# A change to a kernel

A Trainium2 kernel in Tile for eight cores. Each change is traced through the code before it is run; then its result is given, and at the end why.

## The inputs

From the reference program:

~~~python
D_MODEL = 1024
BATCH = 1
SEQ = 1024
DEPTH = 1
ATTN_HEADS = 8
KV_HEADS = 2
HEAD_DIM = 64
ATTN_WIDTH = ATTN_HEADS * HEAD_DIM
KV_WIDTH = KV_HEADS * HEAD_DIM
CONV_CHANNELS = D_MODEL - ATTN_WIDTH
MIX_WIDTH = ATTN_WIDTH + CONV_CHANNELS
IN_WIDTH = ATTN_WIDTH + 2 * KV_WIDTH + 2 * CONV_CHANNELS
CONV_KERNEL = 31
WINDOW = 128
BLOCK = 128
ROPE_THETA = 10000.0
PEER_HEADS = 8
N_KEYS = 128
N_EXPERTS = N_KEYS * N_KEYS
PEER_QDIM = 256
PEER_TOPK = 16
PEER_BLOCK = 128
EPS = 1e-6
NEG = -1e30
kernel_name = "hymba_conformer_swa_peer_block"
_drawn_inputs = setup_float32
def setup_float32(seed: int = 0) -> dict:
    key = jax.random.key(0)
    ks = jax.random.split(key, 20)
    f32 = jnp.float32
    L = DEPTH
    def gain(k, n):
        return (1.0 + 0.02 * jax.random.normal(k, (L, n), f32))
    return {
        "x": jax.random.normal(ks[0], (BATCH, SEQ, D_MODEL), f32),
        "norm_mix_g": gain(ks[1], D_MODEL),
        "w_in": jax.random.normal(ks[2], (L, D_MODEL, IN_WIDTH), f32) * D_MODEL ** -0.5,
        "conv_w": jax.random.normal(ks[3], (L, CONV_KERNEL, CONV_CHANNELS), f32) * CONV_KERNEL ** -0.5,
        "conv_b": 0.02 * jax.random.normal(ks[4], (L, CONV_CHANNELS), f32),
        "conv_ln_g": gain(ks[5], CONV_CHANNELS),
        "conv_ln_b": 0.02 * jax.random.normal(ks[6], (L, CONV_CHANNELS), f32),
        "attn_sinks": 0.5 * jax.random.normal(ks[7], (L, ATTN_HEADS), f32),
        "attn_out_g": gain(ks[8], ATTN_WIDTH),
        "conv_out_g": gain(ks[9], CONV_CHANNELS),
        "w_out": jax.random.normal(ks[10], (L, MIX_WIDTH, D_MODEL), f32) * (0.5 * MIX_WIDTH ** -0.5),
        "norm_ffn_g": gain(ks[11], D_MODEL),
        "peer_w_q": jax.random.normal(ks[12], (L, D_MODEL, PEER_HEADS * PEER_QDIM), f32) * D_MODEL ** -0.5,
        "peer_sub_keys": jax.random.normal(ks[13], (L, PEER_HEADS, 2, N_KEYS, PEER_QDIM // 2), f32) * (PEER_QDIM // 2) ** -0.5,
        "peer_u": jax.random.normal(ks[14], (L, N_EXPERTS, D_MODEL), f32) * D_MODEL ** -0.5,
        "peer_v": jax.random.normal(ks[15], (L, N_EXPERTS, D_MODEL), f32) * 0.5,
        "final_norm_g": (1.0 + 0.02 * jax.random.normal(ks[16], (D_MODEL,), f32)),
    }
def setup_float32(seed=0):
    import zlib
    import numpy as np
    out = dict(_drawn_inputs(seed))
    spreads = {}
    factors = {'conv_ln_b': 2.792,
     'attn_sinks': 8.0,
     'attn_out_g': 2.986,
     'conv_out_g': 2.864,
     'final_norm_g': 2.86}
    for name, (base, spread) in spreads.items():
        noise = np.random.default_rng([zlib.crc32(name.encode()), seed]).standard_normal(out[name].shape)
        drawn = base * np.exp(spread * noise) if base else spread * noise
        out[name] = __import__('jax').numpy.asarray(drawn.astype(out[name].dtype))
    for name, factor in factors.items():
        out[name] = (out[name] * factor).astype(out[name].dtype)
    return out
def setup_inputs():
    return {k: jnp.asarray(v).astype(jnp.bfloat16) for k, v in setup_float32(0).items()}
~~~

## The kernel

This version passes the check below. Lines that stand in the diff are not repeated here, as marked.

~~~python
import numpy as np
import ml_dtypes
from concourse import mybir
import concourse.bass as bass
F32 = mybir.dt.float32
BF = mybir.dt.bfloat16
U32 = mybir.dt.uint32
I32 = mybir.dt.int32
AF = mybir.ActivationFunctionType
OP = mybir.AluOpType
AX = mybir.AxisListType
G8 = [list(range(8))]
EPS = 1e-6
P = 128
TB = 8
PT = 32
NP = 4
def input_shard_spec():
    s = (None, ("core_a", "core_b", "hbm"), None)
    return {"peer_u": s, "peer_v": s}
def _tables():
    half = 32
    inv = (np.float32(10000.0) ** (-np.arange(half, dtype=np.float32) / np.float32(half))).astype(np.float32)
    tab = np.zeros((8, P, 2 * 64 + 1), np.float32)
    mask = np.zeros((8, P, 256), np.float32)
    qi = np.arange(P)[:, None]
    kj = np.arange(256)[None]
    rel = qi + P - kj
    band = (rel >= 0) & (rel < 128)
    for c in range(8):
        for w in range(2):
            pos = np.maximum(np.arange(P) + (c - 1 + w) * P, 0).astype(np.float32)
            ang = pos[:, None] * inv[None]
            tab[c, :, w * 64:w * 64 + 32] = np.cos(ang)
            tab[c, :, w * 64 + 32:w * 64 + 64] = np.sin(ang)
        tab[c, :, 128] = 1.0 if c > 0 else 0.0
# ... lines 37 to 47 stand in the diff
    x = ins["x"][0]
    pers = tc.sbuf_pool(name="pers", bufs=1)
    pers_p = pers.__enter__()
    ps_cm = tc.psum_pool(name="ps", bufs=2)
    ps = ps_cm.__enter__()
    def mm():
        return ps.tile([P, 512], F32, tag="mm", name="mm")
    def tr(n=8):
        return ps.tile([P, n, P], BF, tag="tr", name="tr")
    def ac():
        return ps.tile([P, 512], F32, tag="ac", name="ac")
    def cv():
        return ps.tile([P, 512], F32, tag="cv", name="cv", bufs=1)
    def utp():
        return ps.tile([P, 8, P], BF, tag="ut", name="ut", bufs=1)
    ident = pers_p.tile([P, P], BF, name="ident")
    tab = pers_p.tile([P, 129], F32, name="tab")
    gcol = pers_p.tile([P, 24], F32, name="gcol")
    h = pers_p.tile([P, 1024], F32, name="h")
    uT = pers_p.tile([P, 8, 16, P], BF, name="uT")
# ... lines 68 to 74 stand in the diff
        GP.tensor_tensor(out=out, in0=t[:], in1=mhalf[:], op=OP.pow)
    mhalf = pers_p.tile([P, 1], F32, name="mhalf")
    GP.memset(mhalf[:], -0.5)
    v16 = pers_p.tile([P, 8, 2, 16], F32, name="v16")
    ix = pers_p.tile([P, 8, 2, 16], U32, name="ix")
    up_cm = tc.sbuf_pool(name="upool", bufs=1)
    UP = up_cm.__enter__()
    early_cm = tc.sbuf_pool(name="early", bufs=1)
    E = early_cm.__enter__()
    pid = SY.partition_id()
    x2 = E.tile([P, 2, 1024], BF, name="x2")
    SY.dma_start(out=x2[:, 1], in_=x[bass.ds(pid * P, P), :])
    SY.dma_start(out=x2[:, 0], in_=x[bass.ds(((pid + 7) % 8) * P, P), :])
    S.dma_start(out=ident[:], in_=ident_d[:, :])
    gr = E.tile([24, P], BF, name="gr")
    S.dma_start(out=gr[0:8], in_=ins["norm_mix_g"][0].rearrange("(a p) -> a p", p=P))
    S.dma_start(out=gr[8:12], in_=ins["attn_out_g"][0].rearrange("(a p) -> a p", p=P))
    S.dma_start(out=gr[12:16], in_=ins["conv_out_g"][0].rearrange("(a p) -> a p", p=P))
    S.dma_start(out=gr[16:24], in_=ins["norm_ffn_g"][0].rearrange("(a p) -> a p", p=P))
    cw = E.tile([32, 512], BF, name="cw")
    V.memset(cw[:], 0.0)
    S.dma_start(out=cw[0:31], in_=ins["conv_w"][0])
    sinkb = E.tile([P, 8], BF, name="sinkb")
    GP.dma_start(out=sinkb[:], in_=ins["attn_sinks"][0:1, :].broadcast_to([P, 8]))
    cb = E.tile([1, 512], BF, name="cb")
    GP.dma_start(out=cb[:], in_=ins["conv_b"][0:1, :])
    warm = pers_p.tile([P, 1], F32, name="warm")
    V.memset(warm[:], 0.0)
    S.activation(warm[:], warm[:], AF.Exp)
    win = pers_p.tile([P, 8, 2048], BF, tag="wA", name="win")
    winv = ins["w_in"][0].rearrange("(c p) n -> p c n", p=P)
    for j in range(4):
        SY.dma_start(out=win[:, 2 * j:2 * j + 2, 0:768], in_=winv[:, 2 * j:2 * j + 2, 0:768])
    SY.dma_start(out=tab[:], in_=tab_d[bass.ds(pid, 1), :, :].rearrange("o p f -> (o p) f"))
    for c in range(2):
        for s_ in range(2):
            o = 768 + s_ * 512 + c * 256
            SY.dma_start(out=win[:, :, o:o + 256], in_=winv[:, :, o:o + 256])
    maskt = E.tile([P, 256], BF, name="maskt")
    SY.dma_start(out=maskt[:], in_=mask_d[bass.ds(pid, 1), :, :].rearrange("o p f -> (o p) f"))
    kn = E.tile([P, 16, P], BF, name="kn")
    SY.dma_start(out=kn[:], in_=ins["peer_sub_keys"][0].rearrange("h p (a j) c -> (h p a) j c", j=16))
    unat = []
    uv = ins["peer_u"][0].rearrange("(c p) d -> p c d", p=P)
    def uload(j):
        un = UP.tile([P, 2, 1024], BF, tag="unat", name="unat", bufs=3)
        SY.dma_start(out=un[:], in_=uv[:, 2 * j:2 * j + 2])
        unat.append(un)
    wout = E.tile([P, 8, 1024], BF, name="wout")
    woutv = ins["w_out"][0].rearrange("(c p) n -> p c n", p=P)
    SY.dma_start(out=wout[:, 0:4], in_=woutv[:, 0:4])
    lng = E.tile([P, 512], BF, name="lng")
    SY.dma_start(out=lng[:], in_=ins["conv_ln_g"][0:1, :].broadcast_to([P, 512]))
    lnb = E.tile([P, 512], BF, name="lnb")
    SY.dma_start(out=lnb[:], in_=ins["conv_ln_b"][0:1, :].broadcast_to([P, 512]))
    SY.dma_start(out=wout[:, 4:8], in_=woutv[:, 4:8])
    uload(0)
    wq = pers_p.tile([P, 8, 2048], BF, tag="wA", name="wq")
    wqv = ins["peer_w_q"][0].rearrange("(c p) n -> p c n", p=P)
    for j in range(4):
# ... lines 135 to 143 stand in the diff
    xns = []
    for w in (1, 0):
        ss = E.tile([P, 1], F32, name="ss", tag="ss", bufs=4)
        sq = E.tile([P, 1024], BF, name="sq", tag="sq", bufs=2)
        S.activation(sq[:], x2[:, w], AF.Square, accum_out=ss[:])
        rs = E.tile([P, 1], F32, name="rs", tag="rs", bufs=4)
        pow_rstd(rs[:], ss[:], E, 1.0 / 1024, EPS)
        xn = E.tile([P, 1024], BF, name="xn", tag="xn", bufs=2)
        V.tensor_scalar(out=xn[:], in0=x2[:, w], scalar1=rs[:], scalar2=None, op0=OP.mult)
        xns.append(xn)
        if w == 1:
            gps = utp()
            T.transpose(gps[:, 0, 0:24], gr[:], ident[0:24, 0:24])
            for c in range(4):
                T.transpose(gps[:, 4 + c, 0:32], cw[:, c * P:(c + 1) * P], ident[0:32, 0:32])
            V.tensor_copy(gcol[:], gps[:, 0, 0:24])
            V.tensor_scalar(out=gcol[:, 12:16], in0=gcol[:, 12:16], scalar1=0.5, scalar2=None, op0=OP.mult)
            cwT = E.tile([P, 4, 32], BF, name="cwT")
            V.tensor_scalar(out=cwT[:], in0=gps[:, 4:8, 0:32], scalar1=0.5, scalar2=None, op0=OP.mult)
    tp1 = tr()
    for c in range(8):
        T.transpose(tp1[:, c], xns[0][:, c * P:(c + 1) * P], ident[:])
    V.tensor_tensor(out=hnT[:, :, P:256], in0=tp1[:], in1=gcol[:, 0:8].unsqueeze(2).broadcast_to([P, 8, P]), op=OP.mult)
    tp0 = tr()
    for c in range(8):
        T.transpose(tp0[:, c], xns[1][:, c * P:(c + 1) * P], ident[:])
    for c in range(8):
        S.activation(hnT[:, c, 0:P], tp0[:, c], AF.Copy, scale=gcol[:, c:c + 1])
    dg0 = E.tile([P, P, 32], BF, name="dg0", tag="dg", bufs=3)
    dg1 = E.tile([P, P, 32], BF, name="dg1", tag="dg", bufs=3)
    hv = hall[:].rearrange("p (z a) c t -> p z (a c t)", z=2).rearrange("p z (t j) -> p z t j", j=32)
# ... lines 175 to 180 stand in the diff
    ones1 = E.tile([1, P], BF, name="ones1")
    V.memset(ones1[:], 1.0)
    sinkf = E.tile([P, 8], F32, name="sinkf")
    V.tensor_copy(sinkf[:], sinkb[:])
    nsink = E.tile([P, 8], F32, name="nsink")
    V.tensor_scalar(out=nsink[:], in0=sinkf[:], scalar1=-1.0, scalar2=None, op0=OP.mult)
    qps = mm()
    for c in range(8):
        T.matmul(qps[:], lhsT=hnT[:, c, P:256], rhs=win[:, c, 0:512], start=(c == 0), stop=(c == 7))
    kvps = mm()
    for w in (1, 0):
        for c in range(8):
            T.matmul(kvps[:, w * 256:(w + 1) * 256], lhsT=hnT[:, c, w * P:(w + 1) * P], rhs=win[:, c, 512:768], start=(c == 0), stop=(c == 7))
    qr = E.tile([P, 4, 2, 64], BF, name="qr")
    t1 = E.tile([P, 16, 32], F32, name="t1", tag="t1")
    t2 = E.tile([P, 16, 32], F32, name="t2", tag="t2")
    q3 = qps[:].rearrange("p (g f) -> p g f", f=32)
    V.tensor_tensor(out=t1[:], in0=q3, in1=tab[:, 64:96].unsqueeze(1).broadcast_to([P, 16, 32]), op=OP.mult)
    V.tensor_tensor(out=t2[:], in0=q3, in1=tab[:, 96:128].unsqueeze(1).broadcast_to([P, 16, 32]), op=OP.mult)
    t1v = t1[:].rearrange("p (k j h) f -> p k j h f", k=2, j=4, h=2)
    t2v = t2[:].rearrange("p (k j h) f -> p k j h f", k=2, j=4, h=2)
    qrv = qr[:].rearrange("p j k (h f) -> p k j h f", h=2)
    V.tensor_tensor(out=qrv[:, :, :, 0], in0=t1v[:, :, :, 0], in1=t2v[:, :, :, 1], op=OP.subtract)
    V.tensor_tensor(out=qrv[:, :, :, 1], in0=t1v[:, :, :, 1], in1=t2v[:, :, :, 0], op=OP.add)
    kr = E.tile([P, 2, 2, 64], BF, name="kr")
    vv = E.tile([P, 2, P], BF, name="vv")
    kv4 = kvps[:].rearrange("p (w f) -> p w f", w=2)
    S.copy(vv[:], kv4[:, :, 128:256])
    k3 = kv4[:, :, 0:128].rearrange("p w (g f) -> p w g f", f=32)
    tabv = tab[:, 0:128].rearrange("p (w h f) -> p w h f", w=2, h=2)
    a1 = E.tile([P, 2, 4, 32], F32, name="a1", tag="t1")
    a2 = E.tile([P, 2, 4, 32], F32, name="a2", tag="t2")
    V.tensor_tensor(out=a1[:], in0=k3, in1=tabv[:, :, 0:1].broadcast_to([P, 2, 4, 32]), op=OP.mult)
    V.tensor_tensor(out=a2[:], in0=k3, in1=tabv[:, :, 1:2].broadcast_to([P, 2, 4, 32]), op=OP.mult)
    a1v = a1[:].rearrange("p w (k h) f -> p (w k) h f", h=2)
    a2v = a2[:].rearrange("p w (k h) f -> p (w k) h f", h=2)
    krv = kr[:].rearrange("p w k (h f) -> p (w k) h f", h=2)
    V.tensor_tensor(out=krv[:, :, 0], in0=a1v[:, :, 0], in1=a2v[:, :, 1], op=OP.subtract)
    V.tensor_tensor(out=krv[:, :, 1], in0=a1v[:, :, 1], in1=a2v[:, :, 0], op=OP.add)
    ut = E.tile([P, 4, 160], BF, name="ut")
    qkT = E.tile([P, 6, P], BF, name="qkT")
    for c in range(4):
        ab = ac()
        for s_ in range(2):
            for d in range(8):
                o = 768 + s_ * 512 + c * P
                T.matmul(ab[:, s_ * 160:(s_ + 1) * 160], lhsT=win[:, d, o:o + P], rhs=hnT[:, d, 96:256], start=(d == 0), stop=(d == 7))
        th = E.tile([P, 160], F32, name="th", tag="th", bufs=2)
        S.activation(th[:], ab[:, 160:320], AF.Tanh, scale=0.5)
        V.scalar_tensor_tensor(out=ut[:, c], in0=th[:], scalar=1.0, in1=ab[:, 0:160], op0=OP.add, op1=OP.mult)
        V.tensor_scalar(out=ut[:, c, 0:32], in0=ut[:, c, 0:32], scalar1=tab[:, 128:129], scalar2=None, op0=OP.mult)
        if c == 0:
            dgb(1)
        if c == 1:
            tp = tr()
            for j in range(4):
                T.transpose(tp[:, j], qr[:, j].rearrange("p k f -> p (k f)"), ident[:])
            for w in range(2):
                T.transpose(tp[:, 4 + w], kr[:, w].rearrange("p k f -> p (k f)"), ident[:])
            V.tensor_copy(qkT[:], tp[:, 0:6])
    cvp = cv()
    st = E.tile([P, 4, 6], F32, name="st")
    def conv(c):
        if c == 0:
            T.matmul(cvp[:], lhsT=ones1[:], rhs=cb[:], start=True, stop=False, skip_group_check=True)
        for j in range(31):
            T.matmul(cvp[:, c * P:(c + 1) * P], lhsT=ut[:, c, j + 2:j + 130], rhs=dgs[c][:, :, j], start=False, stop=(j == 30), skip_group_check=True)
    def utr(i1):
        tp = utp()
        for c in range(8):
            T.transpose(tp[:, c], unat[i1 // 2][:, i1 % 2, c * P:(c + 1) * P], ident[:])
        S.copy(uT[:, :, i1], tp[:])
    smax = E.tile([P, 8], F32, name="smax")
    negm = E.tile([P, 8], F32, name="negm")
    pr = E.tile([P, 8, 256], BF, name="pr")
    den = E.tile([P, 8], F32, name="den")
    prT = E.tile([P, 8, 2, P], BF, name="prT")
    def satt(g):
        k = g // 2
        sp = ac()[:].rearrange("p (j n) -> p j n", j=2)
        T.matmul(sp, lhsT=ident[:], rhs=maskt[:].unsqueeze(1).broadcast_to([P, 2, 256]), start=True, stop=False, skip_group_check=True)
        for j in range(2):
            T.matmul(sp[:, j], lhsT=qkT[k * 64:(k + 1) * 64, (g % 2) * 2 + j], rhs=qkT[k * 64:(k + 1) * 64, 4:6], start=False, stop=True, skip_group_check=True)
        hs = slice(2 * g, 2 * g + 2)
        V.tensor_reduce(out=smax[:, hs], in_=sp, axis=AX.X, op=OP.max)
        V.scalar_tensor_tensor(out=negm[:, hs], in0=smax[:, hs], scalar=-0.125, in1=nsink[:, hs], op0=OP.mult, op1=OP.min)
        for j in range(2):
            hh = 2 * g + j
            S.activation(pr[:, hh], sp[:, j], AF.Exp, bias=negm[:, hh:hh + 1], scale=0.125, accum_out=den[:, hh:hh + 1])
    def ptr(g):
        tp = tr()
        for i in range(8):
            hh, b = g * 4 + i // 2, i % 2
            T.transpose(tp[:, i], pr[:, hh, b * P:(b + 1) * P], ident[:])
        V.tensor_copy(prT[:, g * 4:g * 4 + 4].rearrange("p h b q -> p (h b) q"), tp[:])
    satt(0)
    satt(1)
    conv(0)
    satt(2)
    satt(3)
    es = E.tile([P, 8], F32, name="es")
    V.tensor_tensor(out=es[:], in0=sinkf[:], in1=negm[:], op=OP.add)
    S.activation(es[:], es[:], AF.Exp)
    V.tensor_tensor(out=den[:], in0=den[:], in1=es[:], op=OP.add)
# ... lines 285 to 344 stand in the diff
        V.tensor_tensor(out=zT[:, 2 * i:2 * i + 2], in0=tpz[:, 2 * i:2 * i + 2], in1=gcol[:, 12 + 2 * i:14 + 2 * i].unsqueeze(2).broadcast_to([P, 2, P]), op=OP.mult)
    rs2 = E.tile([P, 1], F32, name="rs2")
    sst = E.tile([P, 1], F32, name="sst")
# ... lines 348 to 367 stand in the diff
    pow_rstd(rsh[:], sth[:], E, 1.0 / 1024, EPS)
# ... lines 369 to 381 stand in the diff
        cc.wait_inc(r, inc, acquire=[hall[:]])
    early_cm.__exit__(None, None, None)
    qT = UP.tile([P, 16, P], BF, name="qT")
    def qproj(g):
        qp = mm()
        for i in range(4):
            n = g * 4 + i
            for c in range(8):
                T.matmul(qp[:, i * P:(i + 1) * P], lhsT=wq[:, c, n * P:(n + 1) * P], rhs=hn2T[:, c], start=(c == 0), stop=(c == 7))
        S.copy(qT[:, g * 4:g * 4 + 4], qp[:].rearrange("p (i t) -> p i t", i=4))
    def score(g):
        sc = ac()[:].rearrange("p (i k) -> p i k", i=4)
        for i in range(4):
            T.matmul(sc[:, i], lhsT=qT[:, g * 4 + i], rhs=keysT[:, g * 4 + i], start=True, stop=True)
        for i in range(4):
            n = g * 4 + i
            hh, pp = n // 2, n % 2
            va, vb = v16[:, hh, pp, 0:8], v16[:, hh, pp, 8:16]
            tmp = UP.tile([P, P], F32, name="tmp", tag="tmp", bufs=3)
            V.max(out=va, in_=sc[:, i])
            V.match_replace(out=tmp[:], in_to_replace=va, in_values=sc[:, i], imm_value=-3e38)
            V.max_index(out=ix[:, hh, pp, 0:8], in_max=va, in_values=sc[:, i])
# ... lines 404 to 410 stand in the diff
    qproj(2)
    score(1)
    utr(4)
    qproj(3)
    score(2)
    utr(5)
    score(3)
    ms.__exit__(None, None, None)
    for i1 in range(6, 16):
        utr(i1)
    up_cm.__exit__(None, None, None)
    late_cm = tc.sbuf_pool(name="late", bufs=1, reuse_waits="tile")
    L = late_cm.__enter__()
    gxs = [L.tile([P, 8, 16 * PT], BF, name="gx%d" % p) for p in range(NP)]
    iota = L.tile([P, P, TB], BF, name="iota")
    GP.iota(iota[:], pattern=[[1, P], [0, TB]], base=0, channel_multiplier=0, allow_small_or_imprecise_dtypes=True)
    vt = L.tile([P, 16, 1024], BF, name="vt")
    vvw = ins["peer_v"][0].rearrange("(c p) d -> p c d", p=P)
    for j in range(4):
        GP.dma_start(out=vt[:, 4 * j:4 * j + 4], in_=vvw[:, 4 * j:4 * j + 4])
    mid_cm = tc.sbuf_pool(name="mid", bufs=1, reuse_waits="tile")
    M = mid_cm.__enter__()
    iota16 = M.tile([P, 16, P], BF, name="iota16")
    GP.iota(iota16[:], pattern=[[1, 16], [0, P]], base=0, channel_multiplier=0, allow_small_or_imprecise_dtypes=True)
    ixb = M.tile([P, 8, 2, 16], BF, name="ixb")
    V.tensor_copy(ixb[:], ix[:])
    cand = M.tile([P, 8, 64], F32, name="cand")
    for (o, na, a0, nb) in ((0, 1, 0, 16), (16, 3, 1, 8), (40, 4, 4, 4), (56, 8, 8, 1)):
        V.tensor_tensor(
            out=cand[:, :, o:o + na * nb].rearrange("p h (a b) -> p h a b", a=na),
            in0=v16[:, :, 0, a0:a0 + na].unsqueeze(3).broadcast_to([P, 8, na, nb]),
            in1=v16[:, :, 1, 0:nb].unsqueeze(2).broadcast_to([P, 8, na, nb]), op=OP.add)
    best = M.tile([P, 8, 16], F32, name="best")
    pos = M.tile([P, 8, 16], U32, name="pos")
    for hh in range(8):
        tmp2 = M.tile([P, 64], F32, name="tmp2", tag="tmp2", bufs=3)
        V.max(out=best[:, hh, 0:8], in_=cand[:, hh])
        V.match_replace(out=tmp2[:], in_to_replace=best[:, hh, 0:8], in_values=cand[:, hh], imm_value=-3e38)
        V.max(out=best[:, hh, 8:16], in_=tmp2[:])
        V.max_index(out=pos[:, hh, 0:8], in_max=best[:, hh, 0:8], in_values=cand[:, hh])
        V.max_index(out=pos[:, hh, 8:16], in_max=best[:, hh, 8:16], in_values=tmp2[:])
    ge = M.tile([P, 8, 16], F32, name="ge")
    V.tensor_tensor(out=ge[:], in0=best[:], in1=best[:, :, 0:1].broadcast_to([P, 8, 16]), op=OP.subtract)
    S.activation(ge[:], ge[:], AF.Exp)
    gs = M.tile([P, 8], F32, name="gs")
    V.tensor_reduce(out=gs[:], in_=ge[:], axis=AX.X, op=OP.add)
    gr_ = M.tile([P, 8], F32, name="gr_")
    V.reciprocal(gr_[:], gs[:])
    gb = M.tile([P, 8, 16], BF, name="gb")
    V.tensor_tensor(out=gb[:], in0=ge[:], in1=gr_[:].unsqueeze(2).broadcast_to([P, 8, 16]), op=OP.mult)
    pi = pos[:].rearrange("p h k -> p (h k)")
    def it(nm, dt=U32):
        return M.tile([P, P], dt, name=nm)
    s3, s2 = it("s3"), it("s2")
    af, a_2, pf = it("af", F32), it("a_2", F32), it("pf", F32)
    V.tensor_single_scalar(out=s3[:], in_=pi, scalar=3, op=OP.logical_shift_right)
    V.tensor_single_scalar(out=s2[:], in_=pi, scalar=2, op=OP.logical_shift_right)
    V.tensor_copy(pf[:], pi)
    V.tensor_scalar(out=af[:], in0=s3[:], scalar1=-1.0, scalar2=0.0, op0=OP.add, op1=OP.max)
    V.scalar_tensor_tensor(out=a_2[:], in0=s2[:], scalar=-6.0, in1=af[:], op0=OP.add, op1=OP.max)
    aix = it("aix", BF)
    V.scalar_tensor_tensor(out=aix[:], in0=pf[:], scalar=-48.0, in1=a_2[:], op0=OP.add, op1=OP.max)
    m1, m2, m3 = it("m1", F32), it("m2", F32), it("m3", F32)
    V.tensor_scalar(out=m1[:], in0=pf[:], scalar1=15.5, scalar2=-8.0, op0=OP.is_ge, op1=OP.mult)
    V.tensor_scalar(out=m2[:], in0=pf[:], scalar1=39.5, scalar2=-4.0, op0=OP.is_ge, op1=OP.mult)
    V.tensor_scalar(out=m3[:], in0=pf[:], scalar1=55.5, scalar2=-3.0, op0=OP.is_ge, op1=OP.mult)
    V.tensor_tensor(out=m1[:], in0=m1[:], in1=m2[:], op=OP.add)
    mi = it("mi")
    V.scalar_tensor_tensor(out=mi[:], in0=m1[:], scalar=15.0, in1=m3[:], op0=OP.add, op1=OP.add)
    bi = it("bi")
    V.tensor_tensor(out=bi[:], in0=pi, in1=mi[:], op=OP.bitwise_and)
    bix = it("bix", BF)
    V.tensor_copy(bix[:], bi[:])
    idT = []
    for w, src in ((0, aix), (1, bix)):
        eq = M.tile([P, 16, P], BF, name="eq", tag="eq", bufs=1)
        V.tensor_tensor(out=eq[:], in0=iota16[:], in1=src[:].unsqueeze(1).broadcast_to([P, 16, P]), op=OP.is_equal)
        pm = cv()
        V.tensor_tensor(
            out=eq[:].rearrange("p a (h k) -> p h a k", h=8), in0=eq[:].rearrange("p a (h k) -> p h a k", h=8),
            in1=ixb[:, :, w].unsqueeze(3).broadcast_to([P, 8, 16, 16]), op=OP.mult)
        for a in range(16):
            T.matmul(pm[:, 0:P], lhsT=eq[:, a], rhs=ident[:], start=(a == 0), stop=(a == 15))
        idt = L.tile([P, P], BF, name="idT%d" % w)
        V.tensor_copy(idt[:], pm[:, 0:P])
        idT.append(idt)
    tp = tr()
    T.transpose(tp[:, 0], gb[:].rearrange("p h k -> p (h k)"), ident[:])
    gT = L.tile([P, P], BF, name="gT")
    V.tensor_copy(gT[:], tp[:, 0])
    mid_cm.__exit__(None, None, None)
    Grs = []
    for p in range(NP):
        gm = L.tile([P, P, PT], BF, name="gm", tag="gm", bufs=2)
        for b in range(PT // TB):
            t0 = p * PT + b * TB
            A = L.tile([P, P, TB], BF, name="A", tag="A", bufs=2)
            B = L.tile([P, P, TB], BF, name="B", tag="B", bufs=2)
            V.tensor_tensor(out=A[:], in0=iota[:], in1=idT[0][:, t0:t0 + TB].unsqueeze(1).broadcast_to([P, P, TB]), op=OP.is_equal)
            V.tensor_tensor(out=A[:], in0=A[:], in1=gT[:, t0:t0 + TB].unsqueeze(1).broadcast_to([P, P, TB]), op=OP.mult)
            V.tensor_tensor(out=B[:], in0=iota[:], in1=idT[1][:, t0:t0 + TB].unsqueeze(1).broadcast_to([P, P, TB]), op=OP.is_equal)
            for q in range(TB // 4):
                gp = ps.tile([P, 4, P], F32, tag="tr", name="gp")
                for i in range(4):
                    T.matmul(gp[:, i], lhsT=B[:, :, q * 4 + i], rhs=A[:, :, q * 4 + i], start=True, stop=True)
                S.copy(gm[:, :, b * TB + q * 4:b * TB + q * 4 + 4], gp[:].rearrange("p t i -> p i t"))
        gx = gxs[p]
        with tc.collective(replica_groups=G8, shared_outs=[gx[:]], sems=1) as cc:
            (r,) = cc.sems
            inc = cc.remote_dma_broadcast_einops(gx[:], gm[:].rearrange("p (s i) t -> p s (i t)", s=8), remote_sem=r, rearrange="R p S f -> S p R f")
            cc.wait_inc(r, inc, acquire=[gx[:]])
        Grs.append(gx)
    act = pers_p.tile([P, 16, 1024], BF, tag="wA", name="act")
    for i1 in range(16):
        for n in range(2):
            up = mm()
            for c in range(8):
                T.matmul(up[:], lhsT=uT[:, c, i1], rhs=hall[:, n * 4:n * 4 + 4, c], start=(c == 0), stop=(c == 7))
            S.activation(act[:, i1, n * 512:(n + 1) * 512], up[:], AF.Gelu)
# ... lines 530 to 543 stand in the diff
    def gate(p):
        av = act[:].rearrange("p i (r t) -> p i r t", r=8)[:, :, :, p * PT:(p + 1) * PT]
        gv = Grs[p][:].rearrange("p r (i t) -> p i r t", i=16)
# ... lines 547 to 616 stand in the diff
    ps_cm.__exit__(None, None, None)
    pers.__exit__(None, None, None)
~~~

## The check

Each version is built for the chip and then run in the instruction-level simulator with its race detector on. The run must end, and the outputs must be finite and agree with the reference within bounds. A version can fail by a data race, a semaphore race, a deadlock, NaN or inf, wrong values, a read of memory that it has not written, or a refusal by the build. The simulator fills memory that was never written with NaN and refuses most reads of bytes that still belong to an earlier tile. Tile gives a tile its slot at its first write; tiles of one tag take their slots in the order in which the code first writes them, while other ready work may be reordered; a deadlock over slots is found when the kernel is built.

## Change 1, to the kernel above

~~~diff
--- before.py
+++ after.py
@@ -37,11 +37,13 @@
         ok = band & ((c > 0) | (kj >= P))
         mask[c] = np.where(ok, 0.0, -1e30)
     ident = np.eye(P, dtype=np.float32)
-    return tab, mask.astype(ml_dtypes.bfloat16), ident.astype(ml_dtypes.bfloat16)
+    blk = np.tile(np.eye(PT, dtype=np.float32), (4, 4))
+    return blk, tab, mask.astype(ml_dtypes.bfloat16), ident.astype(ml_dtypes.bfloat16)
 def kernel(tc, ins, outs):
     nc = tc.nc
     V, S, T, GP, SY = nc.vector, nc.scalar, nc.tensor, nc.gpsimd, nc.sync
-    tab_np, mask_np, ident_np = _tables()
+    blk_np, tab_np, mask_np, ident_np = _tables()
+    blk_d = nc.inline_tensor(blk_np, "k_blk")
     tab_d = nc.inline_tensor(tab_np, "k_tab")
     mask_d = nc.inline_tensor(mask_np, "k_mask")
     ident_d = nc.inline_tensor(ident_np, "k_ident")
@@ -68,7 +70,7 @@
     keysT = pers_p.tile([P, 16, P], BF, name="keysT")
     hn2T = pers_p.tile([P, 8, P], BF, name="hn2T")
     hall = pers_p.tile([P, 8, 8, P], BF, name="hall")
-    gfb = pers_p.tile([P, 1024], BF, name="gfb")
+    gfb4 = pers_p.tile([P, 256], BF, name="gfb4")
     def pow_rstd(out, in_, pool, a, b, post=None):
         t = pool.tile([P, 1], F32, name="pw_t", tag="pw_t", bufs=4)
         V.tensor_scalar(out=t[:], in0=in_, scalar1=a, scalar2=b, op0=OP.mult, op1=OP.add)
@@ -135,9 +137,10 @@
         SY.dma_start(out=wq[:, :, j * 512:(j + 1) * 512], in_=wqv[:, :, j * 512:(j + 1) * 512])
     for j in range(1, 8):
         uload(j)
-    SY.dma_start(out=gfb[:], in_=ins["final_norm_g"][:].unsqueeze(0).broadcast_to([P, 1024]))
     ms = tc.manual_schedule(engines={mybir.EngineType.PE, mybir.EngineType.DVE, mybir.EngineType.Activation})
     ms.__enter__()
+    msp = tc.manual_schedule(engines={mybir.EngineType.Pool})
+    msp.__enter__()
     identx = E.tile([P, P, 32], BF, name="identx", tag="dg", bufs=3)
     GP.tensor_copy(identx[:], ident[:].unsqueeze(2).broadcast_to([P, P, 32]))
     hnT = E.tile([P, 8, 256], BF, name="hnT")
@@ -175,6 +178,7 @@
     dgs = [dg0[:], dg1[:], hv[:, 0], hv[:, 1]]
     for c in (2, 3):
         GP.tensor_tensor(out=dgs[c], in0=identx[:], in1=cwT[:, c].unsqueeze(1).broadcast_to([P, P, 32]), op=OP.mult)
+    msp.__exit__(None, None, None)
     def dgb(c):
         V.tensor_tensor(out=dgs[c], in0=identx[:], in1=cwT[:, c].unsqueeze(1).broadcast_to([P, P, 32]), op=OP.mult)
     dgb(0)
@@ -285,60 +289,65 @@
     rden = E.tile([P, 8], F32, name="rden")
     V.reciprocal(rden[:], den[:])
     conv(1)
+    ptr(0)
+    ptr(1)
+    conv(2)
+    for c in range(2):
+        V.bn_stats(st[:, c], cvp[:, c * P:(c + 1) * P])
+    ops = mm()
+    for hh in range(8):
+        kv = hh // 4
+        for b in range(2):
+            T.matmul(ops[:, hh * 64:(hh + 1) * 64], lhsT=prT[:, hh, b], rhs=vv[:, b, kv * 64:(kv + 1) * 64], start=(b == 0), stop=(b == 1))
+    an = E.tile([P, 512], BF, name="an")
+    V.tensor_tensor(out=an[:].rearrange("p (h f) -> p h f", h=8), in0=ops[:].rearrange("p (h f) -> p h f", h=8), in1=rden[:].unsqueeze(2).broadcast_to([P, 8, 64]), op=OP.mult)
     for g in range(2):
         tp = tr()
         for i in range(8):
             T.transpose(tp[:, i], kn[:, g * 8 + i], ident[:])
         S.copy(keysT[:].rearrange("p n (a j) -> p j n a", j=16)[:, g * 8:g * 8 + 8], tp[:].rearrange("p j (n a) -> p j n a", a=8))
-    conv(2)
-    ptr(0)
-    ptr(1)
-    for c in range(3):
-        V.bn_stats(st[:, c], cvp[:, c * P:(c + 1) * P])
+    sqa = E.tile([P, 512], BF, name="sqa")
+    ssa = E.tile([P, 1], F32, name="ssa")
+    S.activation(sqa[:], an[:], AF.Square, accum_out=ssa[:])
+    rsa = E.tile([P, 1], F32, name="rsa")
+    pow_rstd(rsa[:], ssa[:], E, 1.0 / 512, EPS)
+    anT = E.tile([P, 4, P], BF, name="anT")
+    tp = tr()
+    for c in range(4):
+        T.transpose(tp[:, c], an[:, c * P:(c + 1) * P], ident[:])
+    V.tensor_tensor(out=anT[:], in0=tp[:, 0:4], in1=gcol[:, 8:12].unsqueeze(2).broadcast_to([P, 4, P]), op=OP.mult)
+    V.bn_stats(st[:, 2], cvp[:, 2 * P:3 * P])
     conv(3)
     V.bn_stats(st[:, 3], cvp[:, 3 * P:4 * P])
     mv = E.tile([P, 2], F32, name="mv")
     V.bn_aggr(mv[:], st[:].rearrange("p a b -> p (a b)"))
     rsc = E.tile([P, 1], F32, name="rsc")
     pow_rstd(rsc[:], mv[:, 1:2], E, 1.0, EPS)
-    ops = mm()
-    for hh in range(8):
-        kv = hh // 4
-        for b in range(2):
-            T.matmul(ops[:, hh * 64:(hh + 1) * 64], lhsT=prT[:, hh, b], rhs=vv[:, b, kv * 64:(kv + 1) * 64], start=(b == 0), stop=(b == 1))
+    yas = [mm(), mm()]
+    for n in range(2):
+        for c in range(4):
+            T.matmul(yas[n][:], lhsT=anT[:, c], rhs=wout[:, c, n * 512:(n + 1) * 512], start=(c == 0), stop=(c == 3))
+    for n in range(2):
+        ns = slice(n * 512, n * 512 + 512)
+        S.activation(h[:, ns], yas[n][:], AF.Copy, scale=rsa[:])
+        GP.tensor_tensor(out=h[:, ns], in0=h[:, ns], in1=x2[:, 1, ns], op=OP.add)
     utr(0)
     zc = E.tile([P, 512], F32, name="zc", tag="t1")
     V.scalar_tensor_tensor(out=zc[:], in0=cvp[:], scalar=mv[:, 0:1], in1=lng[:], op0=OP.subtract, op1=OP.mult)
-    an = E.tile([P, 512], BF, name="an")
-    V.tensor_tensor(out=an[:].rearrange("p (h f) -> p h f", h=8), in0=ops[:].rearrange("p (h f) -> p h f", h=8), in1=rden[:].unsqueeze(2).broadcast_to([P, 8, 64]), op=OP.mult)
     z = E.tile([P, 512], F32, name="z", tag="t2")
     tz = E.tile([P, 512], F32, name="tz")
     sb = E.tile([P, 512], BF, name="sb")
-    sqa = E.tile([P, 512], BF, name="sqa")
-    ssa = E.tile([P, 1], F32, name="ssa")
     ssc = E.tile([P, 2], F32, name="ssc")
-    anT = E.tile([P, 4, P], BF, name="anT")
     zT = E.tile([P, 4, P], BF, name="zT")
-    S.activation(sqa[:], an[:], AF.Square, accum_out=ssa[:])
     for i in range(2):
         hs = slice(i * 256, i * 256 + 256)
         V.scalar_tensor_tensor(out=z[:, hs], in0=zc[:, hs], scalar=rsc[:], in1=lnb[:, hs], op0=OP.mult, op1=OP.add)
         S.activation(tz[:, hs], z[:, hs], AF.Tanh, scale=0.5)
-    rsa = E.tile([P, 1], F32, name="rsa")
-    pow_rstd(rsa[:], ssa[:], E, 1.0 / 512, EPS)
-    tp = tr()
-    for c in range(4):
-        T.transpose(tp[:, c], an[:, c * P:(c + 1) * P], ident[:])
-    V.tensor_tensor(out=anT[:], in0=tp[:, 0:4], in1=gcol[:, 8:12].unsqueeze(2).broadcast_to([P, 4, P]), op=OP.mult)
     tpz = tr()
     for i in range(2):
         hs = slice(i * 256, i * 256 + 256)
         V.scalar_tensor_tensor(out=sb[:, hs], in0=tz[:, hs], scalar=1.0, in1=z[:, hs], op0=OP.add, op1=OP.mult)
         S.activation(sqa[:, hs], sb[:, hs], AF.Square, accum_out=ssc[:, i:i + 1])
-    yas = [mm(), mm()]
-    for n in range(2):
-        for c in range(4):
-            T.matmul(yas[n][:], lhsT=anT[:, c], rhs=wout[:, c, n * 512:(n + 1) * 512], start=(c == 0), stop=(c == 3))
     for i in range(2):
         for c in (2 * i, 2 * i + 1):
             T.transpose(tpz[:, c], sb[:, c * P:(c + 1) * P], ident[:])
@@ -348,20 +357,17 @@
     V.tensor_tensor(out=sst[:], in0=ssc[:, 0:1], in1=ssc[:, 1:2], op=OP.add)
     pow_rstd(rs2[:], sst[:], E, 0.25 / 512, EPS)
     ycs = [ac(), ac()]
-    for i in range(2):
-        for n in range(2):
-            for c in (2 * i, 2 * i + 1):
-                T.matmul(ycs[n][:], lhsT=zT[:, c], rhs=wout[:, 4 + c, n * 512:(n + 1) * 512], start=(c == 0), stop=(c == 3))
     for n in range(2):
-        ns = slice(n * 512, n * 512 + 512)
-        V.scalar_tensor_tensor(out=h[:, ns], in0=yas[n][:], scalar=rsa[:], in1=x2[:, 1, ns], op0=OP.mult, op1=OP.add)
+        for c in range(4):
+            T.matmul(ycs[n][:], lhsT=zT[:, c], rhs=wout[:, 4 + c, n * 512:(n + 1) * 512], start=(c == 0), stop=(c == 3))
+    utr(1)
+    utr(2)
     ssh = E.tile([P, 2], F32, name="ssh")
     sqh = E.tile([P, 1024], BF, name="sqh", tag="sq", bufs=2)
     for n in range(2):
         ns = slice(n * 512, n * 512 + 512)
         V.scalar_tensor_tensor(out=h[:, ns], in0=ycs[n][:], scalar=rs2[:], in1=h[:, ns], op0=OP.mult, op1=OP.add)
         S.activation(sqh[:, ns], h[:, ns], AF.Square, accum_out=ssh[:, n:n + 1])
-    utr(1)
     rsh = E.tile([P, 1], F32, name="rsh")
     sth = E.tile([P, 1], F32, name="sth")
     V.tensor_tensor(out=sth[:], in0=ssh[:, 0:1], in1=ssh[:, 1:2], op=OP.add)
@@ -369,13 +375,11 @@
     hn2 = E.tile([P, 1024], BF, name="hn2")
     V.tensor_scalar(out=hn2[:, 0:512], in0=h[:, 0:512], scalar1=rsh[:], scalar2=None, op0=OP.mult)
     S.activation(hn2[:, 512:1024], h[:, 512:1024], AF.Copy, scale=rsh[:])
-    tp = tr()
-    for c in range(8):
-        T.transpose(tp[:, c], hn2[:, c * P:(c + 1) * P], ident[:])
-    V.tensor_tensor(out=hn2T[:, 0:4], in0=tp[:, 0:4], in1=gcol[:, 16:20].unsqueeze(2).broadcast_to([P, 4, P]), op=OP.mult)
-    for c in (6, 7):
-        S.activation(hn2T[:, c], tp[:, c], AF.Copy, scale=gcol[:, 16 + c:17 + c])
-    V.tensor_tensor(out=hn2T[:, 4:6], in0=tp[:, 4:6], in1=gcol[:, 20:22].unsqueeze(2).broadcast_to([P, 2, P]), op=OP.mult)
+    for g in range(2):
+        tp = tr()
+        for c in range(4):
+            T.transpose(tp[:, c], hn2[:, (g * 4 + c) * P:(g * 4 + c + 1) * P], ident[:])
+        V.tensor_tensor(out=hn2T[:, g * 4:g * 4 + 4], in0=tp[:, 0:4], in1=gcol[:, 16 + g * 4:20 + g * 4].unsqueeze(2).broadcast_to([P, 4, P]), op=OP.mult)
     with tc.collective(replica_groups=G8, shared_outs=[hall[:]], sems=1) as cc:
         (r,) = cc.sems
         inc = cc.remote_dma_broadcast_einops(hall[:], hn2T[:], remote_sem=r, repeat="R p c t -> S p R c t")
@@ -404,7 +408,6 @@
             V.max(out=vb, in_=tmp[:])
             V.max_index(out=ix[:, hh, pp, 8:16], in_max=vb, in_values=tmp[:])
     qproj(0)
-    utr(2)
     qproj(1)
     score(0)
     utr(3)
@@ -530,14 +533,23 @@
     tail_cm = tc.sbuf_pool(name="tail", bufs=1, reuse_waits="tile")
     TL = tail_cm.__enter__()
     ysum = TL.tile([P, 8, P], BF, name="ysum")
-    ssf = TL.tile([P, 2], F32, name="ssf")
-    rsf = TL.tile([P, 1], F32, name="rsf")
-    rt = TL.tile([P, 1], F32, name="rt")
-    sqf = TL.tile([P, 1024], BF, name="sqf")
-    of = TL.tile([P, 1024], BF, name="of")
-    oall = hall[:].rearrange("p r c t -> p r (c t)")
-    op_s = [TL.tile([P, 8, 8, PT], BF, name="op_%d" % p, tag="op_", bufs=2) for p in range(NP)]
+    ssf = TL.tile([P, NP], F32, name="ssf")
+    rsf = TL.tile([P, NP], F32, name="rsf")
+    rt = TL.tile([P, NP], F32, name="rt")
+    sqf = TL.tile([P, 256], BF, name="sqf")
+    of = TL.tile([P, NP, 256], BF, name="of")
+    h4 = TL.tile([P, NP, 256], F32, name="h4")
+    blk = TL.tile([P, P], F32, name="blk")
+    SY.dma_start(out=blk[:], in_=blk_d[:, :])
+    for k in range(4):
+        ks, kd = slice(32 * k, 32 * k + 32), slice(256 * k, 256 * k + 256)
+        SY.dma_start(out=gfb4[ks], in_=ins["final_norm_g"][kd].unsqueeze(0).broadcast_to([32, 256]))
+        for p in range(NP):
+            SY.dma_start(out=h4[ks, p], in_=h[32 * p:32 * p + 32, kd])
+    oall = hall[:].rearrange("p (q a) c t -> p q (a c t)", q=NP).rearrange("p q (r d) -> p q r d", r=8)
+    op_s = [TL.tile([P, 8 * 8 * PT], BF, name="op_%d" % p, tag="op_", bufs=2) for p in range(NP)]
     oxs = [None] * NP
+    last = NP - 1
     ms = tc.manual_schedule(engines={mybir.EngineType.PE, mybir.EngineType.DVE, mybir.EngineType.Activation})
     ms.__enter__()
     avs = []
@@ -547,70 +559,78 @@
         for q in range(4):
             V.tensor_tensor(out=av[:, 4 * q:4 * q + 4], in0=av[:, 4 * q:4 * q + 4], in1=gv[:, 4 * q:4 * q + 4], op=OP.mult)
         avs.append(av)
+    def halves(t, p):
+        z = 2 if p == last else 1
+        return t[:].rearrange("p (z s c t) -> p z s c t", z=z, s=8, t=PT)
     def vmm(p, g):
         ap_ = ac()[:].rearrange("p (c n) -> p c n", c=2)
         for c in range(2):
             d0 = (g * 2 + c) * P
             for i1 in range(16):
                 T.matmul(ap_[:, c], lhsT=vt[:, i1, d0:d0 + P], rhs=avs[p][:, i1], start=(i1 == 0), stop=(i1 == 15))
-        S.copy(op_s[p][:, :, g * 2:g * 2 + 2].rearrange("p s c t -> p c s t"), ap_.rearrange("p c (s t) -> p c s t", s=8))
-    def send(p):
-        ox = TL.tile([P, 8, 8 * PT], BF, name="ox", tag="ox", bufs=2)
-        with tc.collective(replica_groups=G8, shared_outs=[ox[:]], sems=1) as cc:
+        ov = halves(op_s[p], p)
+        z, gg = (g // 2, g % 2) if p == last else (0, g)
+        S.copy(ov[:, z, :, gg * 2:gg * 2 + 2].rearrange("p s c t -> p c s t"), ap_.rearrange("p c (s t) -> p c s t", s=8))
+    def send(p, z=0):
+        if z == 0:
+            oxs[p] = TL.tile([P, 8 * 8 * PT], BF, name="ox", tag="ox", bufs=2)
+        src, dst = halves(op_s[p], p)[:, z], halves(oxs[p], p)[:, z]
+        dst = dst.rearrange("p s c t -> p s (c t)")
+        with tc.collective(replica_groups=G8, shared_outs=[dst], sems=1) as cc:
             (r,) = cc.sems
-            inc = cc.remote_dma_broadcast_einops(ox[:], op_s[p][:].rearrange("p s c t -> p s (c t)"), remote_sem=r, rearrange="R p S f -> S p R f")
-            cc.wait_inc(r, inc, acquire=[ox[:]])
-        oxs[p] = ox
-    def reduce(p):
-        oxv = oxs[p][:].rearrange("p r (c t) -> p c t r", c=8)
-        nd = 8 if p < NP - 1 else 5
+            inc = cc.remote_dma_broadcast_einops(dst, src.rearrange("p s c t -> p s (c t)"), remote_sem=r, rearrange="R p S f -> S p R f")
+            cc.wait_inc(r, inc, acquire=[dst])
+    def reduce(p, z, c0, c1):
+        oxv = halves(oxs[p], p)[:, z].rearrange("p r c t -> p c t r")
+        nz = 4 * z
         with nc.allow_low_precision("sum of eight partials, f32 inside"):
-            for (a, b) in (((0, 8),) if nd == 8 else ((0, 3), (3, 5))):
-                V.tensor_reduce(out=ysum[:, a:b, p * PT:(p + 1) * PT], in_=oxv[:, a:b], axis=AX.X, op=OP.add)
-    def fin(p):
-        lo, hi = p * PT, (p + 1) * PT
-        nd = 8 if p < NP - 1 else 5
-        if nd < 8:
-            tq = mm()
-            oxr = oxs[p][:].rearrange("p r (c t) -> p r c t", c=8)
-            for c in range(nd, 8):
-                for r_ in range(8):
-                    T.matmul(tq[lo:hi, (c - nd) * P:(c - nd + 1) * P], lhsT=oxr[:, r_, c], rhs=ident[:], start=(r_ == 0), stop=(r_ == 7))
-        tp = tr()
-        for c in range(nd):
-            T.transpose(tp[lo:hi, c], ysum[:, c, lo:hi], ident[:])
-        if nd < 8:
-            V.tensor_tensor(out=h[lo:hi, nd * P:], in0=h[lo:hi, nd * P:], in1=tq[lo:hi, 0:(8 - nd) * P], op=OP.add)
-            S.activation(sqf[lo:hi, nd * P:], h[lo:hi, nd * P:], AF.Square, accum_out=ssf[lo:hi, 1:2])
-        V.tensor_tensor(out=h[lo:hi, 0:nd * P], in0=h[lo:hi, 0:nd * P], in1=tp[lo:hi, 0:nd].rearrange("p c d -> p (c d)"), op=OP.add)
-        S.activation(sqf[lo:hi, 0:nd * P], h[lo:hi, 0:nd * P], AF.Square, accum_out=ssf[lo:hi, 0:1])
-        if nd < 8:
-            V.tensor_tensor(out=ssf[lo:hi, 0:1], in0=ssf[lo:hi, 0:1], in1=ssf[lo:hi, 1:2], op=OP.add)
-        V.tensor_scalar(out=rt[lo:hi], in0=ssf[lo:hi, 0:1], scalar1=1.0 / 1024, scalar2=EPS, op0=OP.mult, op1=OP.add)
-        GP.tensor_tensor(out=rsf[lo:hi], in0=rt[lo:hi], in1=mhalf[lo:hi], op=OP.pow)
-        V.scalar_tensor_tensor(out=of[lo:hi], in0=h[lo:hi], scalar=rsf[lo:hi], in1=gfb[lo:hi], op0=OP.mult, op1=OP.mult)
-        with tc.collective(replica_groups=G8, shared_outs=[oall[lo:hi]], sems=1) as cc:
+            V.tensor_reduce(out=ysum[:, c0:c1, p * PT:(p + 1) * PT], in_=oxv[:, c0 - nz:c1 - nz], axis=AX.X, op=OP.add)
+    def back(p, tq, cs):
+        for c in cs:
+            k, i = c // 2, c % 2
+            T.matmul(tq[32 * k:32 * k + 32, i * P:(i + 1) * P], lhsT=ysum[:, c, p * PT:(p + 1) * PT], rhs=ident[:], start=True, stop=True)
+    def fin(p, tq):
+        V.tensor_tensor(out=h4[:, p], in0=h4[:, p], in1=tq[:, 0:256], op=OP.add)
+        S.activation(sqf[:], h4[:, p], AF.Square, accum_out=ssf[:, p:p + 1])
+        sm = cv()
+        T.matmul(sm[:, 0:1], lhsT=blk[:], rhs=ssf[:, p:p + 1], start=True, stop=True)
+        V.tensor_scalar(out=rt[:, p:p + 1], in0=sm[:, 0:1], scalar1=1.0 / 1024, scalar2=EPS, op0=OP.mult, op1=OP.add)
+        GP.tensor_tensor(out=rsf[:, p:p + 1], in0=rt[:, p:p + 1], in1=mhalf[:], op=OP.pow)
+        V.scalar_tensor_tensor(out=of[:, p], in0=h4[:, p], scalar=rsf[:, p:p + 1], in1=gfb4[:], op0=OP.mult, op1=OP.mult)
+        oa = oall[:, p]
+        with tc.collective(replica_groups=G8, shared_outs=[oa], sems=1) as cc:
             (r,) = cc.sems
-            inc = cc.remote_dma_broadcast_einops(oall[lo:hi], of[lo:hi], remote_sem=r, repeat="R p f -> S p R f")
-            cc.wait_inc(r, inc, acquire=[oall[lo:hi]])
-        SY.dma_start(out=outs[0][0].rearrange("(r p) d -> p r d", p=P)[lo:hi], in_=oall[lo:hi])
+            inc = cc.remote_dma_broadcast_einops(oa, of[:, p], remote_sem=r, repeat="R p f -> S p R f")
+            cc.wait_inc(r, inc, acquire=[oa])
+        ov = outs[0][0].rearrange("(r q t) (k d) -> q k t r d", q=NP, t=PT, k=4)
+        for k in range(4):
+            SY.dma_start(out=ov[p, k], in_=oa[32 * k:32 * k + 32])
     gate(0)
     for p in range(NP):
         vmm(p, 0)
+        if p:
+            reduce(p - 1, 0, 0, 8)
+        vmm(p, 1)
+        if p == last:
+            send(p, 0)
+        if p:
+            tq = mm()
+            back(p - 1, tq, range(8))
+            fin(p - 1, tq)
         if p + 1 < NP:
             gate(p + 1)
-        vmm(p, 1)
-        if p:
-            reduce(p - 1)
-            vmm(p, 2)
-            fin(p - 1)
-            vmm(p, 3)
-        else:
-            vmm(p, 2)
-            vmm(p, 3)
-        send(p)
-    reduce(NP - 1)
-    fin(NP - 1)
+        vmm(p, 2)
+        vmm(p, 3)
+        send(p, 1 if p == last else 0)
+    reduce(last, 0, 0, 4)
+    tq = mm()
+    back(last, tq, range(4))
+    oxr = halves(oxs[last], last)[:, 1]
+    for r_ in range(8):
+        T.matmul(tq[96:128, P:2 * P], lhsT=oxr[:, r_, 3], rhs=ident[:], start=(r_ == 0), stop=(r_ == 7))
+    reduce(last, 1, 4, 7)
+    back(last, tq, range(4, 7))
+    fin(last, tq)
     ms.__exit__(None, None, None)
     tail_cm.__exit__(None, None, None)
     late_cm.__exit__(None, None, None)
~~~

### Trace

1. Hunks in order.
   - `_tables`: a fourth constant `blk`, [128,128] f32, and its inline tensor `k_blk`.
   - `gfb` [P,1024] becomes `gfb4` [P,256].
   - The `gfb` load goes, and a nested `manual_schedule` for Pool, `msp`, opens there and closes after the `dgs` 2 and 3 products.
   - Attention: `ptr` moves ahead of `conv(2)`, `ops`, `an`, `anT` ahead of `conv(3)`, and `yas` ahead of `zc`; `keysT` moves; tags `tr`, `mm`, `cv`.
   - `h` is now written by ACT, then Pool adds `x2`; the `ycs` loop is reordered; `utr(1)` and `utr(2)` are moved.
   - `hn2T` comes from two `tr` tiles, and the old `utr(2)` is removed.
   - Tail: tiles `h4`, `blk`, `of`, `sqf`; new views of `hall`, `op_s`, `ox`; the last pass is sent in two halves; new `back` and `fin`; the main loop is reordered.

2. Pool order under `msp`. Could fixed order make a cycle? Pool gets the `identx` copy, the pow for w=1, the pow for w=0, then the products for c=2 and c=3. DVE makes the w=1 `t`, then `xn`, `gcol` and `cwT`, and only then the w=0 `t`. Each Pool item needs only DVE work whose own Pool need is an earlier Pool item. `mhalf` is set by `GP.memset(mhalf[:], -0.5)` before the block. No cycle. The inner context exits before the outer one.

3. Moved attention work. `ptr(0)` and `ptr(1)` read `pr`, finished by `satt(3)`; `ops` reads `prT` and `vv`; `an` reads `rden`, which is written just above. `mm` takes `qps`, `kvps`, `ops`, `yas[0]`, `yas[1]` in two slots. `yas[0]` needs the `kvps` slot, released by the `vv`, `a1`, `a2` reads long before, and `yas[1]` needs `ops`, released by `an`. DVE emits `an` before anything that needs `yas`. The `tr` order is ptr, ptr, keys, keys, anT, tpz; each tile's reader is an ACT or DVE copy that stands before the next need. This closes.

4. The `cvp` bank. `bn_stats` for columns 0 and 1 follows `conv(2)` in DVE order, that for column 2 precedes `conv(3)`, and that for column 3 follows it. Does a read in the middle of accumulation break anything? The bias matmul with `start=True` covers the whole bank and every later one has `start=False`. The Trainium skill's PSUM page says a synchronised read of a partial sum is allowed and that VectorE does not change the bits. PE against DVE in one bank of one tensor is serialized by Tile's bank tracker. The quarters are still read, all four, before `bn_aggr`.

5. `h`. ACT writes `yas*rsa`, Pool adds `x2[:, 1, ns]`, and DVE then adds `ycs*rs2`. All Pool operands are in SBUF. The sum equals the removed `yas*rsa + x2`. The RAW chain runs through one tile, so waits are generated. `x2` is in E, which exits later.
   `rsa` is now made earlier than its `scale=rsa[:]` use. The `sqa` dump is rewritten by the `sb` squares on the same engine and nobody reads it.

6. `utr`. `ut` has one slot. PE does utr(0), the `tpz` transposes, the `ycs` matmuls, utr(1), utr(2). ACT does copy 0, the Tanh and Square pair, then copies 1 and 2. Utr(2) waits only for copy 1, which waits only for utr(1). `unat[1]` is resident, one of three buffers. The later calls printed are utr(4), utr(5) and 6 to 15, with `utr(3)` kept, so every index from 0 to 15 is made once.

7. `hn2T`. g=0 covers c 0..3 with gcol 16:20, and g=1 covers c 4..7 with gcol 20:24. All 8 chunks are written before the broadcast.

8. Tail loads. `h4[32k+t, p]` takes `h[32p+t, 256k:256k+256]`, 16 DMAs that write all 128 partitions and all four p. `h` is finished and not written again. `gfb4[32k:32k+32]` holds gain columns 256k onward, four writes covering the tile. `blk` is loaded whole, and both sides are f32. Growth at the tail: `h4` +4096, `blk` +512, `sqf` −1536, `gfb4` −1536, so about 1.5 KiB net; the total cannot be formed.

9. Views. `halves` for p<3: z=1, s=8, t=32, so c = 2048/256 = 8. For p=3: z=2, so c = 4. `vmm(3, 3)`: z=1, gg=1, c 2:4, that is global chunks 6 and 7, and d0 = 6*128. `vmm(3, 1)`: z=0, chunks 2 and 3. `send(3,0)` follows groups 0 and 1; `send(3,1)` follows groups 2 and 3. `dst` is [P, 8, 128] and the source is the same; for p<3 both are [P, 8, 256].
   Could `oxs[3]` be read before it arrives? Half 0 is read after its own `wait_inc` with `acquire=[dst]`, and half 1 after the second collective, which has its own semaphore. The halves are disjoint byte ranges 0:2048 and 2048:4096.

10. Slots. `ox` has two: `oxs[2]` replaces `oxs[0]`, last read by `reduce(0)` at p=1, before `send(2)`. `oxs[3]` replaces `oxs[1]`, last read by `reduce(1)` at p=2. The same holds for `op_s`: 2 follows 0 once send(0) is done. Under the manual order, p=1 gives PE: vmm 0, vmm 1, back(0), the `sm` matmul, vmm 2, vmm 3. DVE: reduce(0), the h4 add, rt, of, gate(2). ACT: two copies, Square, two copies. `reduce(0)` needs send(0) from all cores, and each core issues it before p=1. At p=3 `send(3,0)` stands before fin(2) on every core, and its data depends only on vmm(3,0..1), so a Pool wait there cannot depend on fin(2). No cycle.

11. `back` for p<3: c=5 gives k=2, i=1, output partitions 64:96, columns 128:256. lhsT is [128,32], rhs the identity, both BF. The eight outputs fill 128 partitions by 256 columns. Each start clears only bits in its bank and quadrant and leaves data, by the PSUM page. For the last pass: c 0..3 fill quadrants 0 and 1. The eight-matmul sum fills quadrant 3, columns 128:256, with oxr index 3, global chunk 7. Then c 4, 5, 6 fill quadrant 2 and quadrant 3, columns 0:128.
   Does c=6 with `start=True` break the group in quadrant 3? That group ended at r_=7, earlier on PE, and matmuls complete in program order. In the reverse order it would be lost; here it is not.

12. `fin`. `h4[:, p] += tq[:, 0:256]` has one PSUM input. Square accumulates each 256-wide part into `ssf[:, p]`. `sm[j]` sums `blk[i,j]*ssf[i]`, which is 1 where i and j agree mod 32: the four parts of one token. Both operands are f32, output one column of the `cv` bank, read after the matmul. `rt[:, p:p + 1]`, `rsf[:, p:p + 1]`, `mhalf` are all [P,1]. `of[:, p]` gets `h4*rsf*gfb4`, aligned by 32k.

13. Output. `oall[:, p]` is [P, 8, 256], the 2048 elements of `hall` at r=2p and 2p+1. `hall` was read by the up matmuls, finished on this core before `gate`; a remote write must wait for that core, which the `shared_outs` claim covers. `ov[p, k]` is [32, 8, 256], token r*128+32p+t, column 256k+d, matching partitions 32k+t. All 16 stores cover the output once.

14. Weighing. No fault is found. The riskiest new access is the last pass's shared `tq` bank with the half-sent `ox`; it is closed by the order of `T.matmul(tq[96:128, P:2 * P], ...)` before `back(last, tq, range(4, 7))` and by a separate `wait_inc` per half. What remains is the unprinted space total and the nested schedule. The forecast is a pass.

Verdict before the run: it passes the check (chance of passing: 82 in 100).

### Result

The version was refused by the build.

~~~text
ValueError: Not enough space for pool "tail" with 25.09375 kb per partition, max_allocated=0 in MemoryType.SB. There was 23.65625 kb per partition left
Pool allocated at kernel.py:572
~~~

## Trying a fix

The build stops at the pool "tail": its tiles ask for 25.09375 kb per partition and 23.65625 are left, so 1472 bytes are missing. The request recounts exactly: `ysum` 2048, `ssf`, `rsf` and `rt` 32 each after padding, `sqf` 512, `of` 2048, `h4` 4096, `blk` 512, two `op_` and two `ox` slots of 4096 each, 25696 bytes in all. The old tail took 22624. The new `h4` and `blk` lines add 4608, while `sqf` gives back 1536 here and `gfb4` 1536 outside. A repair has to free 1472 bytes without moving `h4`, whose regrouped rows the change needs. `keysT` lies in `pers`, holds [P, 16, P] BF, and its last printed readers are the `score` matmuls. Its chunks 0 to 7 have the shape of `ysum`, so `ysum` needs no storage of its own. Narrowing `of` instead would make each pass wait for the previous send.

~~~diff
--- before.py
+++ after.py
@@ -533,5 +533,5 @@
     tail_cm = tc.sbuf_pool(name="tail", bufs=1, reuse_waits="tile")
     TL = tail_cm.__enter__()
-    ysum = TL.tile([P, 8, P], BF, name="ysum")
+    ysum = keysT
     ssf = TL.tile([P, NP], F32, name="ssf")
     rsf = TL.tile([P, NP], F32, name="rsf")
~~~

The tail falls by 2048 bytes to 23648, or 23.09375 kb, against 23.65625 left, so the pool fits with 576 bytes over. `reduce` writes `keysT` chunks before `back` reads them, in the same dtype and shape, and the tracked write waits for the long finished `score` matmuls. What remains is a fault that the refusal hid: the nested schedule, the two-half send, or the new layout of the stores. Chance of passing: 85 in 100.

The patched version passed the check.

The pass confirms that 2048 bytes fewer in the tail fit, and that writing sums into `keysT` is clean in the check; the patched version was not run on a chip. The patch cures the fault and keeps the whole change, giving up only the separate storage of `ysum`. One phrase is too strong: a repair need not work "without moving `h4`", since its regrouped rows could take a slot of `late` whose tile is finished, such as one of the `gm` slots. New storage for `h4` in another open pool would free nothing, because the open pools share one space.

## Why change 1 failed

The deciding rule comes from the message: a pool must fit in what the open pools leave. Before the change the tail of 22624 bytes fitted with 64 to spare, and `h` was the only copy of the residual. The change kept `h` live in `pers` beside `h4`, and the 1536 bytes that `gfb4` gave back there did not cover the tail's growth of 3072.

On a chip. The build refuses this version, so no program exists and nothing reaches a chip.

The trace in hindsight. Step 8 went wrong: "about 1.5 KiB net; the total cannot be formed". The net figure is right, although it counts `gfb4`, a `pers` tile, under the tail. The total could be formed.

At that point the open pools are `pers`, `late` and `tail`; `early`, `upool` and `mid` have exited. Their tiles are all printed, some only in the diff. Before the change they give 97216 for `pers`, 92928 for `late` and 22624 for the tail: 212768 bytes. The Trainium skill's SBUF page gives about 208 KiB usable, 212992 bytes. That leaves 224 bytes (the message implies 64), so 1536 more cannot fit on either figure. The patched version takes 2048 back, which fits on both.

Step 14 then named the space total as unprinted and forecast a pass. The nested schedule, its other doubt, passed in the patched version.

Step 10's "Pool wait" is not one at the `wait_inc`: by default `wait_inc` executes nothing and holds no engine. Step 11's "In the reverse order it would be lost" is false: a `start=True` matmul clears bits and leaves data in the columns it does not write, so `c=6` issued before the eight-matmul group would lose nothing; only a start between that group's own matmuls would.

To carry over. When a change adds storage to any pool, such as `h4` in the tail beside `h` in `pers`, sum every open pool in padded bytes against the usable SBUF. A net growth of 1.5 KiB decides the case when the passing kernel has almost no slack.
